# A change to a kernel

A Trainium2 kernel in raw Bass. Each change is traced through the code before it is run; then its result is given, and at the end why.

## The inputs

From the reference program:

~~~python
D_MODEL = 2048
BATCH = 1
SEQ = 256
DEPTH = 1
CTX_LEN = 256
GRID_W = 64
N_DIR = 2
D_MIX = D_MODEL
SSD_WIDTH = D_MIX // 2
GDN_WIDTH = D_MIX - SSD_WIDTH
SSD_HEAD_DIM = 64
SSD_HEADS = SSD_WIDTH // SSD_HEAD_DIM
SSD_GROUPS = 2
SSD_HEADS_PER_GROUP = SSD_HEADS // SSD_GROUPS
SSD_STATE = 128
SSD_CONV_DIM = SSD_WIDTH + 2 * SSD_GROUPS * SSD_STATE
GDN_HEAD_DIM = 128
GDN_HEADS = GDN_WIDTH // GDN_HEAD_DIM
GDN_CONV_DIM = 3 * GDN_WIDTH
CONV_K = 5
CHUNK = 128
EPS = 1e-6
OFF_XBC = D_MIX
OFF_DT = OFF_XBC + SSD_CONV_DIM
OFF_QKV = OFF_DT + N_DIR * SSD_HEADS
OFF_BETA = OFF_QKV + GDN_CONV_DIM
OFF_ALPHA = OFF_BETA + N_DIR * GDN_HEADS
IN_DIM = OFF_ALPHA + N_DIR * GDN_HEADS
DEPTH_2 = 2
ATTN_WIDTH = D_MODEL // 2
CONV_WIDTH = D_MODEL - ATTN_WIDTH
N_HEADS = 8
HEAD_DV = ATTN_WIDTH // N_HEADS
HEAD_DK = HEAD_DV // 2
N_CONV_GROUPS = 8
CONV_K_2 = 3
D_FF = 4 * D_MODEL
NUM_BUCKETS = 32
MAX_DISTANCE = 128
MAX_EXACT = NUM_BUCKETS // 2
Q_BLOCK = 128
NEG = -1e30
def setup_inputs(seed=0):
    out = dict(first_inputs(seed))
    for name, value in second_inputs(seed + 1).items():
        if name != "x":
            out[name + "_2"] = value
    return out
def setup_inputs(seed=0):
    import zlib
    import numpy as np
    out = dict(_drawn_inputs(seed))
    spreads = {}
    factors = {'conv_ssd_b': 4.064,
     'ssd_d': 2.739,
     'gdn_norm_w': 3.864,
     'q_norm_g_2': 7.083,
     'k_norm_g_2': 5.802,
     'lambda_q1_2': 2.673,
     'subln_g_2': 4.763}
    for name, (base, spread) in spreads.items():
        noise = np.random.default_rng([zlib.crc32(name.encode()), seed]).standard_normal(out[name].shape)
        drawn = base * np.exp(spread * noise) if base else spread * noise
        out[name] = jnp.asarray(drawn.astype(out[name].dtype))
    for name, factor in factors.items():
        out[name] = (out[name] * factor).astype(out[name].dtype)
    return out
~~~

## The kernel

This version passes the check below. Parts that the changes do not touch are left out, as marked.

~~~python
import math
import numpy as np
import concourse.bass as bass
from concourse import mybir
from contextlib import ExitStack
F32 = mybir.dt.float32
F32R = mybir.dt.float32r
ACT = mybir.ActivationFunctionType
ALU = mybir.AluOpType
AX = mybir.AxisListType
ds = bass.ds
P = 128
D = 2048
KT = D // P
L = 256
T = 512
C = T // P
ROW = 64
HG = 8
# ... lines 20 to 24 left out
LEVELS = 7
PACKED = 5
B32 = 32
# ... lines 28 to 35 left out
U_SMALL = 48 - N_GATE
U_GDN = U_SMALL + 1
U_BC = U_GDN + 4 * HG
U_SSD = U_BC + 4
# ... lines 40 to 45 left out
RAW = 4
# ... lines 47 to 52 left out
NATIVE = tuple(n for n in range(U_SMALL) if n % 4 == 2)
SPLIT = [n for n in range(U_SMALL + SPL) if n not in NATIVE]
# ... lines 55 to 57 left out
N_CONST = KEEP + (6 + 2 * LEVELS) * P
# ... lines 59 to 61 left out
                  ("conv_gdn", 24 * TAPS), ("sign", 1), ("dt_bias", 1), ("a_log", 1), ("mul", 1), ("skip", TS),
                  ("ssd_norm", TS), ("gdn_norm", 1), ("attn_norm", LAYERS * KT), ("mlp_norm", LAYERS * KT),
                  ("conv2", LAYERS * HEADS * 3), ("qg", LAYERS), ("kg", LAYERS), ("subln", LAYERS),
                  ("lam", LAYERS * 4 * DK)):
    PAR[_name] = (_at, _w)
    _at += _w
# ... lines 68 to 75 stand in the diff
MLP_ORDER = (("up", 0), ("up", 1), ("down", 0), ("up", 2), ("down", 1), ("up", 3), ("down", 2), ("down", 3))
ORDER = (("up", 0), ("up", 1), ("down", 0), ("up", 2), ("down", 1), ("up", 3), ("down", 2), ("down", 3))
KINDS_G = ("raw", "cum", "beta", "kb", "end", "dec")
KINDS_S = ("raw", "cum", "dt", "dte", "dec")
ORDER = ((2, 3, 0, 1), (3, 2, 1, 0))
def constants():
    i, j = np.arange(P)[:, None], np.arange(P)[None, :]
    out = np.zeros((P, N_CONST), np.float32)
    def put(name, k, a):
        at = CONST[name] + k * P
        out[:, at:at + P] = a
# ... lines 87 to 92 left out
    for d in range(2):
        le = i <= j if d == 0 else i >= j
        lt = j < i if d == 0 else j > i
        put("tri", d, le)
        put("pos", d, np.where(lt, 0.0, BIG))
# ... lines 98 to 113 stand in the diff
    n = np.maximum(dist, 0)
    exact = BUCKETS // 2
    nf = np.maximum(n, exact).astype(np.float32)
    ratio = np.log(nf / np.float32(exact)) / np.float32(math.log(128 / exact))
    large = exact + (ratio * np.float32(BUCKETS - exact)).astype(np.int32)
    bucket = np.where(n < exact, n, np.minimum(large, BUCKETS - 1))
    bucket = np.where(dist < 0, BUCKETS, bucket)
    return (np.arange(BUCKETS + 1)[:, None] == bucket[None, :]).astype(np.float32)
def ada_group(g):
    return g // 2 + (4 if g % 2 == 0 else 0)
def stream_row(n):
    if not isinstance(n, int):
        return n + N_GATE
    if U_BC <= n < U_SSD:
        return U_BC + BC_ORDER[n - U_BC] + N_GATE
# ... lines 129 to 131 left out
class Unit:
    def __init__(self, c, i=0, groups=1):
        self.c, self.i, self.groups = c, i, groups
        self.n = c + i * (4 * groups)
        self.raw = c % RAW
        self.turn = c // RAW + i * groups
        self.bank = c % 2
        early = c < U_SMALL + SPL and c in SPLIT
        order = SPLIT.index(c) if early else c - len(NATIVE)
        self.slot = order % SPL
        self.split = self.n - (c - order) + 1
# ... lines 143 to 146 left out
    def ahead(self, k):
        return Unit(self.c + k, self.i, self.groups)
class Chain:
# ... lines 150 to 152 left out
        self.before, self.per = self.base + self.n, per
        self.base, self.n = i * per + (self.before - start * per), 0
    def end(self, turns):
        assert self.n == self.per, f"{self.n} counted instructions in a turn, not {self.per}"
        self.base, self.n = self.before + turns * self.per, 0
    def add(self, instruction):
        instruction.then_inc(self.sem, 1)
        self.n += 1
        return self.base + self.n
    def wait(self, at=None):
        self.eng.wait_ge(self.sem, self.base + self.n if at is None else at)
    def link(self, instruction):
        self.add(instruction)
        self.wait()
def build(nc, stream, x_dram, const_dram, bucket_dram, par_dram, rel_dram, out_dram, scratch):
    ctx = ExitStack()
    with ctx:
# ... lines 170 to 173 left out
        def put(name, cols, dt=F32, at=None):
            if at is None:
                at = top["at"]
                top["at"] = at + 4 * cols
            assert at + 4 * cols <= 4 * 53200, (name, at + 4 * cols - 4 * 53200)
            assert at % 32 == 0, (name, at)
            return nc.alloc_sbuf_tensor_at(name, [P, cols], dt, offset=ARENA0 + at)
# ... lines 181 to 225 left out
        g_L = put("g_L", 8 * P)
        g_M = [put(f"g_M{j}", 8 * P) for j in range(2)]
        g_X = put("g_X", 8 * P)
        g_X32, g_U32, g_T32 = (g_X[:, k * 8 * B32:(k + 1) * 8 * B32] for k in range(3))
        g_U = put("g_U", 8 * P)
        g_T = put("g_T", 8 * P)
# ... lines 232 to 255 left out
        turned = put("turned", KT * L, at=shared)
        h_lo = put("h_lo", KT * L, F32R)
        mo = put("mo", KT * L, at=shared + 4 * KT * L)
        bias = put("bias", 2 * HEADS * L, at=4 * (RAW * D + 2 * SPL * D + SKEW + KT * L))
# ... lines 260 to 262 left out
        gate_raw = [put(f"gate_raw{k}", D, at=4 * (RAW * D + 2 * SPL * D + SKEW + KT * T + KT * L + k * D)) for k in range(2)]
# ... lines 264 to 280 left out
        psum = [ctx.enter_context(nc.psum_tensor(f"bank{k}", [P, 512], F32)) for k in range(8)]
        def K(name, k=0, w=P):
            at = CONST[name] + k * P
            return keep[:, at:at + w] if at < KEEP else masks[:, at - KEEP:at - KEEP + w]
# ... lines 285 to 287 left out
        IDENT, ONES = K("ident"), K("ones")
        EPS_C, QS_C, ONE_C, ZERO_C = (cols[:, k:k + 1] for k in range(4))
        raw_ready = [sem(f"raw_ready{r}") for r in range(RAW)]
        ld_x = [sem(f"ld_x{r}") for r in range(4)]
        gate_in = [sem(f"gate_in{r}") for r in range(2)]
        hi_ready, lo_ready, unit_done = sem("hi_ready"), sem("lo_ready"), sem("unit_done")
        names = """ld_par ld_masks ld_rel cols_set c_silu c_ready sq0 sq0_used x_sq x_sq_used ss1 rs1_ready coef_set shift_set
# ... lines 295 to 301 stand in the diff
            rel_mm rel_copy rel_out x_loaded ss_mm rs_ready h_hi_ready h_ready2 lam_e lam_d qk_f32 qk_sq rs_qk
            qk_ready qk_ss score_mm v_ready vt_mm vt_ready sc_ready p_exp p_ready pt_mm pt_ready
            av_mm av_sq av_ss av_rs attn_f32 attn_hi conv_f32 conv_hi yt_ready sx_upd relu_ready sq_relu hi_relu
            mlp_ready x_final out_done rel_set bias_ready dve_own act_own pool_own""".split()
        S = {n: sem(n) for n in names}
        def split_act(act, u):
            act.wait_ge(raw_ready[u.raw], (u.turn + 1) * 16)
            if u.frees is not None:
                act.wait_ge(unit_done, u.frees)
            act.copy(w_hi[u.slot][:], raw[u.raw][:]).then_inc(hi_ready, 1)
        def split_dve(dve, u):
            dve.wait_ge(hi_ready, u.split)
            dve.tensor_tensor(w_lo[u.slot][:], raw[u.raw][:], w_hi[u.slot][:], ALU.subtract).then_inc(lo_ready, 1)
        def unit_mm(pe, u, hi, lo, n, comes=None, order=None, part=(0, KT)):
            if part[0] == 0:
                pe.wait_ge(lo_ready, u.split)
# ... lines 318 to 336 left out
        def d3(ap, n):
            return ap.rearrange("p (a b) -> p a b", b=n)
        def rows4(ap):
            return ap.rearrange("p (r w) -> p r w", w=ROW + 2)[:, :, 0:ROW]
        def half_blocks(ap, level, d, which):
            w = 1 << level
            k = (d == 0) == (which == "new")
            return ap.rearrange("p (m two w) -> p m two w", two=2, w=w)[:, :, int(k)]
        def bc(ap2, n):
            return ap2.unsqueeze(2).broadcast_to([P, ap2.shape[1], n])
        def over(ap2, n):
            return ap2.unsqueeze(1).broadcast_to([P, n, ap2.shape[1]])
        block = ctx.enter_context(nc.Block())
        def tiles(eng, g, per, body, own=None):
            if g == 0:
# ... lines 352 to 356 left out
                if own:
                    own.end(2)
# ... lines 359 to 361 left out
        def pairs(eng, head, per=0, own=None):
# ... lines 363 to 369 left out
            if own:
                own.end(HEADS // 2 - 1)
        @block.sync
        def _(sp):
            def load(n, r):
                at = stream_row(n)
                sp.dma_start(raw[r][:], stream[ds(at, 1) if not isinstance(at, int) else slice(at, at + 1)]
                             .rearrange("a p m -> p (a m)")).then_inc(raw_ready[r], 16)
            def free(n):
                if n in NATIVE:
                    sp.wait_ge(unit_done, n + 1)
                else:
                    sp.wait_ge(lo_ready, Unit(n).split)
            for n in range(RAW):
                load(n, n)
            for r in range(4):
                sp.dma_start(d3(xr[:, r * 4 * T:(r + 1) * 4 * T], T),
                             x_dram[r * 512:(r + 1) * 512, :].rearrange("(k p) t -> p k t", p=P)).then_inc(ld_x[r], 16)
            for n in range(RAW, U_SMALL + RAW):
                free(n - RAW)
                load(n, n % RAW)
            for begin, end in ((U_SMALL // RAW + 1, U_BC // RAW), ((U_LAYER + 12) // RAW, N_SEQ // RAW)):
                with sp.Fori(begin, end) as i:
                    for r in range(RAW):
                        sp.wait_ge(lo_ready, i * RAW + (r - RAW + 1 - len(NATIVE)))
                        load(i * RAW + r, r)
                if end == U_BC // RAW:
                    for n in range(end * RAW, (U_LAYER + 12) // RAW * RAW):
                        sp.wait_ge(lo_ready, n - RAW + 1 - len(NATIVE))
                        load(n, n % RAW)
                        if n == U_WOUT + 9:
                            sp.wait_ge(S["y_ready"], 4)
                            sp.dma_start(d3(x_res[:], L), x_dram[:, 0:L].rearrange("(k p) t -> p k t", p=P)).then_inc(S["x_loaded"], 16)
                        if n == U_LAYER + 7:
                            sp.wait_ge(S["flip_read"], 8)
                            sp.dma_start(scratch[1], bias[:]).then_inc(S["rel_out"], 16)
            for n in range(N_SEQ // RAW * RAW, N_SEQ):
                sp.wait_ge(lo_ready, n - RAW + 1 - len(NATIVE))
                load(n, n % RAW)
            for q in range(4):
                sp.wait_ge(S["x_final"], 4 * (q + 1))
                sp.dma_start(out_dram[q * 512:(q + 1) * 512, :].rearrange("(k p) t -> p k t", p=P),
                             d3(x_res[:, q * 4 * L:(q + 1) * 4 * L], L)).then_inc(S["out_done"], 16)
            sp.wait_ge(S["out_done"], 64)
            sp.wait_ge(S["rel_out"], 32)
        @block.gpsimd
        def _(pool):
# ... lines 417 to 431 left out
            with pool.Fori(0, HG) as i:
                pool.wait_ge(S["tok_used"], i + 1)
# ... lines 434 to 445 left out
            pool.dma_start(d3(turned[:], L), bass.AP(scratch[0].tensor, 0, [[1, P], [DIST, 2 * HEADS], [1, L]])
# ... lines 447 to 450 left out
            own.link(pool.memset(n_acc[:], 0.0))
# ... lines 452 to 482 left out
        def _(pe):
            mm = pe.matmul
            def each(bank, pairs, w=P, at=0):
                for n, (lhs, rhs) in enumerate(pairs):
                    last = mm(psum[bank][:, at + n * w:at + (n + 1) * w], lhs, rhs, start=True, stop=True)
                return last
# ... lines 489 to 492 left out
            def blocks(buf, d, n=4):
                return [buf[:, (d * n + c) * P:(d * n + c + 1) * P] for c in range(n)]
# ... lines 495 to 497 left out
            mm(psum[5][0:16, 0:DIST], relb[0:BUCKETS + 1, :], onehot[0:BUCKETS + 1, :], start=True, stop=True).then_inc(S["rel_mm"], 1)
            def squares():
                pe.wait_ge(S["sq0_used"], KT)
                mm(psum[4][:], ONES, rs1[:], start=True, stop=True).then_inc(S["ss1"], 1)
# ... lines 502 to 517 left out
            def halves(u, out, q):
                for w, ready in ((w_hi, hi_ready), (w_lo, lo_ready)):
                    pe.wait_ge(ready, u.split)
                    for k in range(4):
                        m = mm(out[0:4, :], c4[:, (q * 4 + k) * 4:(q * 4 + k) * 4 + 4], w[u.slot][:, k * 512:(k + 1) * 512],
                               start=(q + k == 0 and w is w_hi), stop=(q * 4 + k == 15 and w is w_lo))
                m.then_inc(unit_done, 1)
            for g in range(2 * PAIRS):
                for q in range(4):
                    u = Unit(4 * g + q)
                    (native if u.n in NATIVE else halves)(u, psum[6 + g % 2], q)
                    if u.n == RAW + 1:
# ... lines 530 to 533 left out
            def first_unit(j, k0=0, k1=KT):
                unit_mm(pe, Unit(U_GDN + j), u_hi3, u_lo3, T if j in (1, 2) else L, part=(k0, k1))
# ... lines 536 to 539 left out
            turn(2, [sm_e[:, c * P:(c + 1) * P] for c in range(C)]).then_inc(S["sm_turned"], 1)
# ... lines 541 to 543 left out
            log = d3(tm[:], P)[:, :, 0:48]
            for d in range(2):
                mm(d3(psum[3][:, d * 192:d * 192 + 192], 48), K("tri", d), log, start=True, stop=True)
            mm(d3(psum[4][:, 0:192], 48), ONES, log, start=True, stop=True).then_inc(S["sm_sums"], 1)
            first_unit(2)
            first_unit(3)
            def head(i):
                def ahead(j, k0, k1):
                    unit_mm(pe, Unit(U_GDN + 4 + j, i), u_hi3, u_lo3, T if j in (1, 2) else L, part=(k0, k1))
                pe.wait_ge(S["gw_ready"], i + 1)
                for d in range(2):
                    m = each(6 + d, [(g_w[:, d * 4 + c:d * 4 + c + 1].broadcast_to([P, P]), K("tri", d)) for c in range(C)])
                m.then_inc(S["g_rows"], 1)
                pe.wait_ge(S["sq_ready"], i + 1)
                mm(psum[2][:], ONES, g_X[:, 0:T], start=True, stop=True)
                mm(psum[3][:, 0:L], ONES, g_X[:, T:T + L], start=True, stop=True).then_inc(S["g_ss"], 1)
                ahead(0, 0, KT)
                pe.wait_ge(S["kn_ready"], i + 1)
                kn = [g_k[:, c * P:(c + 1) * P] for c in range(C)]
                each(2, [(k, k) for k in kn]).then_inc(S["gram"], 1)
                each(3, [(kn[c], g_q[:, c * P:(c + 1) * P]) for c in range(2)]).then_inc(S["gram"], 1)
                ahead(1, 0, 8)
                pe.wait_ge(S["u32_set"], i + 1)
                ahead(1, 8, 9)
                def tiles32(bank, w, lhs, rhs):
                    for b in range(8):
                        for g in range(P // B32):
# ... lines 571 to 614 stand in the diff
                        b = d * 4 + c
                        if step:
                            pe.wait_ge(S["s_ready"], i * 6 + (2 * (step - 1) + d + 2))
                            mm(psum[2 + d][:, P:2 * P], kn[c], g_S[:, d * P:(d + 1) * P], start=True, stop=True
                               ).then_inc(S["ks_mm"], 1)
                        if step >= 2:
                            a = d * 2 + c
# ... lines 622 to 628 stand in the diff
                        if step:
                            pe.wait_ge(S["r_ready"], i * 6 + (2 * (step - 1) + d + 2))
                            r = g_r[:, d * P:(d + 1) * P]
                        else:
# ... lines 633 to 639 stand in the diff
                        pe.wait_ge(S["vn_ready"], i * 8 + (2 * step + d + 1))
                        v = g_vn[:, d * P:(d + 1) * P]
                        if step < 3:
                            mm(psum[2 + d][:, 0:P], g_ke[:, b * P:(b + 1) * P], v, start=True, stop=True).then_inc(S["s_mm"], 1)
                        if step >= 2:
                            a = d * 2 + c
                            m = mm(psum[4][:, c * P:(c + 1) * P], v, g_A[:, a * P:(a + 1) * P],
                                   start=False, stop=(step == 3), skip_group_check=True)
                m.then_inc(S["o_mm"], 1)
                pe.wait_ge(S["osq_ready"], i + 1)
                mm(psum[5][:, 0:L], ONES, g_X[:, 0:L], start=True, stop=True).then_inc(S["oss"], 1)
# ... lines 651 to 657 left out
            for g in range(2):
                m = turn(2 + g, [s_bt[:, g * T + c * P:g * T + (c + 1) * P] for c in range(C)])
            for g in range(2):
                m = each(4, [(s_bt[:, g * T + c * P:g * T + (c + 1) * P], s_ct[:, g * L + c * P:g * L + (c + 1) * P])
# ... lines 662 to 664 left out
            def group_sums(g):
                pe.wait_ge(S["grp_sq"], g + 1)
                for k in range(4):
                    m = mm(psum[5][:, 0:L], ONES, s_sq[:, k * L:(k + 1) * L], start=(k == 0), stop=(k == 3))
                m.then_inc(S["grp_ss"], 1)
            for t in range(TS):
# ... lines 671 to 674 left out
                for d in range(2):
                    m = each(3 + d, [(s_w[:, d * 8 + e:d * 8 + e + 1].broadcast_to([P, P]), K("tri", d))
# ... lines 677 to 679 left out
                turn(2, [s_x[t % 2][:, c * P:(c + 1) * P] for c in range(C)]).then_inc(S["s_tok"], 1)
# ... lines 681 to 688 left out
                for d in range(2):
                    m = each(5 + d, [(s_btok[:, g * T + c * P:g * T + (c + 1) * P],
# ... lines 691 to 719 left out
            def flip(k):
                if k >= 5:
                    pe.wait_ge(S["flip_read"], k - 4)
                mm(psum[2 + k % 5][:], K("flip"), turned[:, k * 512:(k + 1) * 512], start=True, stop=True).then_inc(S["flip_mm"], 1)
# ... lines 724 to 758 left out
            for l in range(LAYERS):
# ... lines 760 to 771 left out
                def squares_sum(i, j):
                    pe.wait_ge(S["av_sq"], at(i, j))
                    mm(psum[7][:, L:2 * L], ONES, b_os[:], start=True, stop=True).then_inc(S["av_ss"], 1)
                def head(i, j):
# ... lines 776 to 788 left out
                    mm(psum[2][:], K("blk"), b_qs[:], start=True, stop=True).then_inc(S["qk_ss"], 1)
# ... lines 790 to 793 left out
                    for m_ in range(2):
                        rows = slice(m_ * DK, (m_ + 1) * DK)
                        mm(psum[3 + m_][:, 0:L], b_qk[rows, P:L], b_qk[rows, L:2 * L], start=True, stop=True)
                        m = mm(psum[3 + m_][:, L:L + P], b_qk[rows, 0:P], b_qk[rows, L:L + P], start=True, stop=True)
# ... lines 798 to 803 left out
                for step in (turn_p, p_times_v, squares_sum):
                    step(HEADS // 2 - 1, 1)
# ... lines 806 to 829 left out
        def _(act):
            own = Chain(act, S["act_own"])
            f = act.activation
            def root(out, in_, tmp, scale, last, bias=None):
                own.link(f(tmp, in_, ACT.Ln, bias=EPS_C, scale=scale))
# ... lines 835 to 841 stand in the diff
                m = act.copy(rows4(g_pad[j][:, 2:PADW]), d3(bank[:, 0:L], ROW))
# ... lines 843 to 849 stand in the diff
                m = f(d3(out[:, 0:L], ROW), rows4(g_acc[j][:, 0:264]), ACT.Silu)
                if j:
                    m = f(out[:, L:T], g_acc[j][:, 264:520], ACT.Silu)
                return m
            def squared():
                f(g_X[:, 0:T], g_k[:], ACT.Square)
                f(g_X[:, T:T + L], g_q[:], ACT.Square).then_inc(S["sq_ready"], 1)
            def head(i, more):
                u = Unit(U_GDN, i)
# ... lines 859 to 861 left out
                act.copy(gate, psum[z.bank][:, 0:L])
# ... lines 863 to 865 left out
                own.link(f(g_M[0][:, 0:T], psum[2][:], ACT.Ln, bias=EPS_C))
                f(g_M[0][:, T:T + L], g_M[0][:, T:T + L], ACT.Exp, bias=QS_C, scale=-0.5)
                f(g_M[0][:, 0:T], g_M[0][:, 0:T], ACT.Exp, scale=-0.5).then_inc(S["gr_ready"], 1)
                split_act(act, z.ahead(2))
                act.wait_ge(S["dpre"], i + 1)
                f(g_L[:], g_L[:], ACT.Exp, scale=-1.0)
                f(g_A[:], g_A[:], ACT.Exp)
                f(g_qd[:, 0:L], psum[6][:, 0:L], ACT.Exp)
# ... lines 874 to 895 stand in the diff
                        for b in range(8):
                            k = kind * 8 + b
                            m = act.mul(out[:, b * P:(b + 1) * P], psum[bank][:, b % 4 * P:(b % 4 + 1) * P], g_w[:, k:k + 1])
                        if level == 4:
                            m.then_inc(S["tok_used"], 1)
                act.wait_ge(S["aq_ready"], i + 1)
                for step in range(4):
                    for d in range(2):
                        act.wait_ge(S["vn_mm"], i * 8 + (2 * step + d + 1))
                        act.copy(g_vn[:, d * P:(d + 1) * P], psum[6 + d][:, 0:P]).then_inc(S["vn_ready"], 1)
                    if more and step in (0, 1):
                        silu(i, 1, 2 * step)
                    if step == 2:
                        f(gate, gate, ACT.Silu)
                act.wait_ge(S["o_mm"], i + 1)
                f(g_X[:, 0:L], psum[4][:, 0:L], ACT.Square).then_inc(S["osq_ready"], 1)
# ... lines 912 to 918 left out
                if not more:
                    act.wait_ge(S["conv_done"], i * 3 + 4)
                    padded(Unit(U_BC + 3), 0)
            act.wait_ge(S["cols_set"], 1)
            act.wait_ge(S["ld_par"], 32)
            own.link(f(cs[:], par("c", 0, 2 * KT), ACT.Silu))
            act.copy(d3(c4[:], 4)[:, :, 0:2], d3(cs[:], 2)).then_inc(S["c_silu"], 1)
            for n in range(RAW):
                if n not in NATIVE:
                    split_act(act, Unit(n))
# ... lines 929 to 937 left out
            def modulation_row(g):
                act.wait_ge(unit_done, 4 * g + 4)
                act.copy(mrow[g % 2][0:4, :], psum[6 + g % 2][0:4, :]).then_inc(S["mrow_ready"], 1)
            def high(k):
                act.wait_ge(S["u_f32"], k + 1)
                act.wait_ge(S["shift_set"], k // 4 + 1)
                for v in range(2):
                    x = slice(k * T + v * L, k * T + (v + 1) * L)
# ... lines 946 to 972 left out
            act.copy(tm[:], psum[2][:]).then_inc(S["tm_ready"], 1)
# ... lines 974 to 992 left out
            def x_padded(u):
# ... lines 994 to 996 left out
                act.copy(s_pad[:, PADW:PADW + L], bank[:, L:T]).then_inc(S["sx_pad"], 1)
# ... lines 998 to 1022 left out
            act.copy(s_cb[:], psum[4][:]).then_inc(S["bc_tok"], 1)
# ... lines 1024 to 1030 left out
            def y_high(q):
                act.copy(a_hi[:, q * 1024:(q + 1) * 1024], x_res[:, q * 1024:(q + 1) * 1024]).then_inc(S["y_hi"], 1)
            for g in range(2):
                def tile(i, t, more):
                    act.wait_ge(S["s_pre"], i * 2 + (t + 1))
                    f(s_M[:], s_M[:], ACT.Exp)
                    f(s_C[:, 0:T], psum[3][:], ACT.Exp)
                    f(s_C[:, T:2 * T], psum[4][:], ACT.Exp).then_inc(S["s_exp"], 1)
                    if t == 4:
                        group_squares(0)
                    if t == 5:
                        group_root(0)
                    if more:
                        x_padded(Unit(U_SSD + 2 * t + 1, i))
                        x_silu(i, t + 1)
                        z_silu(i, t, Unit(U_SSD + 2 * t + 2, i))
                    else:
                        z_silu(i, t, Unit(U_SSD + 2 * t + 1, i))
# ... lines 1049 to 1080 left out
            def flipped(k):
                act.wait_ge(S["flip_mm"], k + 1)
                act.copy(bias[:, k * 512:(k + 1) * 512], psum[2 + k % 5][:]).then_inc(S["flip_read"], 1)
# ... lines 1084 to 1098 left out
            for l in range(LAYERS):
# ... lines 1100 to 1113 left out
                def pt_copy(i, j):
                    act.wait_ge(S["pt_mm"], at(i, j))
                    act.copy(b_pt[:], psum[6][:, 0:3 * P]).then_inc(S["pt_ready"], 1)
                def conv_high(i, j):
                    act.wait_ge(S["conv_f32"], at(i, j))
                    act.copy(a_hi[:, ds(i * (2 * L) + (HEADS + j) * L, L)], b_co[:]).then_inc(S["conv_hi"], 1)
# ... lines 1120 to 1125 left out
                def av_hi(i, j):
                    act.wait_ge(S["attn_f32"], at(i, j))
                    act.copy(a_hi[:, ds(i * (2 * L) + j * L, L)], b_o[:]).then_inc(S["attn_hi"], 1)
                def head(i, j):
# ... lines 1130 to 1148 left out
                    act.copy(b_vt[:], psum[5][:, 0:L]).then_inc(S["vt_ready"], 1)
# ... lines 1150 to 1165 left out
                for kind, q in MLP_ORDER:
                    def turn_(i, j):
                        u = Unit(c + j, i)
                        if kind == "up":
# ... lines 1170 to 1173 left out
                            act.copy(a_hi[:, ds(tile, L)], hbuf[:, (2 + j % 2) * L:(3 + j % 2) * L]).then_inc(S["hi_relu"], 1)
# ... lines 1175 to 1181 left out
        def _(dve):
            own = Chain(dve, S["dve_own"])
            tt, ts, stt = dve.tensor_tensor, dve.tensor_scalar, dve.scalar_tensor_tensor
# ... lines 1185 to 1200 left out
            tt(d3(c4[:], 4)[:, :, 2:4], d3(cs[:], 2), d3(c4[:], 4)[:, :, 0:2], ALU.subtract).then_inc(S["c_ready"], 1)
            dve.wait_ge(S["rel_mm"], 1)
            dve.tensor_copy(by_dist[0:16, :], psum[5][0:16, 0:DIST]).then_inc(S["rel_copy"], 1)
            def square_sum():
                for k in range(KT):
                    dve.wait_ge(S["sq0"], k + 1)
                    sq = xsq[:, (k % 2) * T:(k % 2 + 1) * T]
                    if k:
                        dve.wait_ge(S["sq0_used"], k)
                        tt(rs1[:], rs1[:], sq, ALU.add).then_inc(S["sq0_used"], 1)
                    else:
                        dve.tensor_copy(rs1[:], sq).then_inc(S["sq0_used"], 1)
            def coefs(p):
                dve.wait_ge(S["ada_cols"], 2 * p + 1)
                x = slice(32 + 8 * p, 40 + 8 * p)
                tt(d3(mods[:, x], 2), d3(psum[3][:, x], 2), bc(par("b_ada", 16 + 4 * p, 4), 2), ALU.add).then_inc(S["coef_set"], 1)
# ... lines 1217 to 1219 left out
            def shifts(p):
                dve.wait_ge(S["ada_cols"], 2 * p + 2)
                x = slice(8 * p, 8 * p + 8)
                tt(d3(mods[:, x], 2), d3(psum[5][:, x], 2), bc(par("b_ada", 4 * p, 4), 2), ALU.add).then_inc(S["shift_set"], 1)
# ... lines 1224 to 1272 left out
            tt(gend[:], gtot[:], gcum[:], ALU.subtract).then_inc(S["sm_cum"], 1)
# ... lines 1274 to 1297 left out
            dve.memset(g_r[:, P:2 * P], 0.0).then_inc(S["tok_used"], 1)
# ... lines 1299 to 1305 left out
            def head(i, more):
                u = Unit(U_GDN, i)
                dve.wait_ge(S["g_rows"], i + 1)
                for d in range(2):
                    for c in range(C):
                        b = (d * 4 + c) * P
                        stt(g_L[:, b:b + P], psum[6 + d][:, c * P:(c + 1) * P], col(1, d, c), K("pos", d), ALU.subtract, ALU.add)
                for d in range(2):
                    for c in range(2):
                        b = (d * 2 + c) * P
                        m = stt(g_A[:, b:b + P], psum[6 + d][:, c * P:(c + 1) * P], col(1, d, c), K("neg", d), ALU.subtract, ALU.add)
                m.then_inc(S["dpre"], 1)
                dve.wait_ge(S["gr_ready"], i + 1)
                tt(g_q[:], g_q[:], g_M[0][:, T:T + L], ALU.mult)
                tt(g_k[:], g_k[:], g_M[0][:, 0:T], ALU.mult).then_inc(S["kn_ready"], 1)
                split_dve(dve, u.ahead(5))
                dve.wait_ge(S["dexp"], i + 1)
                dve.wait_ge(S["gram"], i * 2 + 1)
                def decays(d):
                    for c in range(C):
                        b = (d * 4 + c) * P
                        m = stt(g_L[:, b:b + P], psum[2][:, c * P:(c + 1) * P], col(2, d, c), g_L[:, b:b + P], ALU.mult, ALU.mult)
                    return own.add(m)
                def half3(a, d):
                    return d3(a[:, d * 512:d * 512 + 512], P)
                def with_one(d):
                    return own.add(tt(half3(g_L, d), half3(g_L, d), over(IDENT, 4), ALU.add))
                def packed_mask(level):
                    at = CONST["level"] - KEEP
                    m = masks[:, at:at + 2 * LEVELS * P].rearrange("p (d r) -> p d r", d=2)[:, :, level * B32:(level + 1) * B32]
                    return m.unsqueeze(2).broadcast_to([P, 2, 4, B32])
                def packed(a):
                    return a.rearrange("p (d c j) -> p d c j", d=2, j=B32)
                def first_t32():
                    full = g_L[:].rearrange("p (d c j) -> p d c j", d=2, j=P)
                    for g in range(P // B32):
                        r = slice(g * B32, (g + 1) * B32)
                        m = tt(packed(g_T32)[r], full[r, :, :, r], packed_mask(0)[r], ALU.mult)
                    return own.add(m)
                def blocks32_to_full(out, src, d):
                    o = out[:, d * 512:d * 512 + 512].rearrange("p (c g j) -> p c g j", g=4, j=B32)
                    x = d3(src[:, d * P:(d + 1) * P], B32).unsqueeze(2).broadcast_to([P, 4, 4, B32])
                    k = d3(K("level", 2), B32).unsqueeze(1).broadcast_to([P, 4, 4, B32])
                    return tt(o, x, k, ALU.mult)
                l0 = decays(0)
                l1 = decays(1)
                own.wait(l0)
                with_one(0)
                own.wait(l1)
                own.wait(with_one(1))
# ... lines 1356 to 1371 stand in the diff
                            tt(g_A[:, d * L:(d + 1) * L], g_A[:, d * L:(d + 1) * L], psum[3][:, 0:L], ALU.mult)
                        for d in range(2):
                            m = tt(g_qd[:, d * L:(d + 1) * L], g_qd[:, d * L:(d + 1) * L], g_q[:], ALU.mult)
                        m.then_inc(S["aq_ready"], 1)
                    if level in SPLIT_AT:
                        split_dve(dve, u.ahead(SPLIT_AT[level]))
                    if level in CONV_AT:
                        (conv_head if more else conv_bc)(i, 1, CONV_AT[level])
# ... lines 1380 to 1395 stand in the diff
                        if step == 0:
                            m = dve.tensor_copy(s, add)
                        else:
                            m = stt(s, s, col(5, d, ORDER[d][step]), add, ALU.mult, ALU.add)
                        m.then_inc(S["s_ready"], 1)
                    for d in range(2):
                        c = ORDER[d][step + 1]
                        b = (d * 4 + c) * P
                        dve.wait_ge(S["ks_mm"], i * 6 + (2 * step + d + 1))
# ... lines 1405 to 1408 left out
                own.link(stt(g_vn[:], psum[4][:, 0:L], par("gdn_norm"), g_M[0][:, L:2 * L], ALU.mult, ALU.mult))
                z = x_res[:, ds(i * L + HG * L, L)]
                tt(z, z, g_vn[:], ALU.mult).then_inc(S["head_done"], 1)
# ... lines 1412 to 1414 left out
            split_dve(dve, Unit(U_GDN + 4))
# ... lines 1416 to 1419 left out
            own.end(HG - 1)
# ... lines 1421 to 1431 left out
            def y_low(q, n):
                dve.wait_ge(S["y_hi"], n)
                x = slice(q * 1024, (q + 1) * 1024)
                tt(a_lo[:, x], x_res[:, x], a_hi[:, x], ALU.subtract).then_inc(S["y_ready"], 1)
            conv_tile(0, 0)
            dve.wait_ge(S["bc_tok"], 1)
            for g in range(2):
                def tile(i, t, more):
                    u = Unit(U_SSD + 2 * t, i)
                    dve.wait_ge(S["s_rows"], i * 2 + (t + 1))
                    for d in range(2):
                        for e in range(4):
                            b = (d * 4 + e) * P
                            k = 16 + d * 8 + e
                            m = stt(s_M[:, b:b + P], psum[3 + d][:, e * P:(e + 1) * P], s_w[:, k:k + 1], K("neg", d),
# ... lines 1447 to 1461 left out
                    for n in (1, 2):
                        own.wait()
# ... lines 1464 to 1491 left out
                    tt(z, z, s_y[:], ALU.mult).then_inc(S["tile_done"], 1)
# ... lines 1493 to 1502 left out
            dve.tensor_reduce(small[:, 16:20], d3(b_s[:, 0:4 * DK], DK), AX.X, ALU.add).then_inc(S["lam_d"], 1)
# ... lines 1504 to 1539 left out
            for k in range(KT):
                own.wait()
# ... lines 1542 to 1544 left out
                tt(x, x, hbuf[:, (k % 4) * L:(k % 4 + 1) * L], ALU.add).then_inc(S["sx_upd"], 1)
# ... lines 1546 to 1552 left out
            for l in range(LAYERS):
# ... lines 1554 to 1560 left out
                def conv_low(i, j):
                    dve.wait_ge(S["conv_hi"], at(i, j))
                    y = ds(i * (2 * L) + (HEADS + j) * L, L)
                    tt(a_lo[:, y], b_co[:], a_hi[:, y], ALU.subtract).then_inc(S["yt_ready"], 1)
                def attn_low(i, j):
                    dve.wait_ge(S["attn_hi"], at(i, j))
                    y = ds(i * (2 * L) + j * L, L)
                    tt(a_lo[:, y], b_o[:], a_hi[:, y], ALU.subtract).then_inc(S["yt_ready"], 1)
                def head(i, j):
# ... lines 1570 to 1603 left out
                    own.wait()
# ... lines 1605 to 1624 left out
                    tt(b_co[:], b_co[:], b_gb[:], ALU.mult).then_inc(S["conv_f32"], 1)
# ... lines 1626 to 1707 left out
        at, w = PAR[name]
# ... lines 1709 to 1749 left out
~~~

## The check

Each version is built for the chip and then run in the instruction-level simulator with its race detector on. The run must end, and the outputs must be finite and agree with the reference within bounds. A version can fail by a data race, a semaphore race, a deadlock, NaN or inf, wrong values, a read of memory that it has not written, or a refusal by the build. The simulator fills memory that was never written with NaN and refuses most reads of bytes that still belong to an earlier tile. The race detector takes semaphore waits and drains, with what follows from them, as order. Queue order serves between TensorE's matmuls and transposes, except in the row-tile case below; on another engine it does not order a compute instruction's write after an earlier compute instruction's read, whatever the distance. It also counts as data races, when nothing orders them, two engines on one PSUM bank and 32-partition quadrant, reads included; two matmuls from different row tiles of one tiling mode into one bank and quadrant; and two Pool instructions in which different Q7 cores both read or both write the same 16 partitions, the cores being counted from each operand's start partition. A wait on an engine's compute instruction covers its earlier compute instructions. Most reads of SBUF or PSUM bytes last written under another tensor's name are refused, padding included.

## Change 1, to the kernel above

~~~diff
--- before.py
+++ after.py
@@ -68,8 +68,9 @@
 N_PAR = _at
 PADW = 4 * (ROW + 2) + 2
 PADT = PADW + L + 2
-FILL_X = (None, (1, 9, 11), (1, 13, 15), (2, 1, 3), (2, 5, 7))
-FILL_U = (None, ((1, 11, 13),), ((1, 15, KT), (2, 0, 1)), ((2, 3, 5),), ((2, 7, 11),))
+FILL_X = (None, (1, 9, 11), (1, 13, 15), (2, 1, 3), (2, 5, 7), (2, 10, 12), (3, 0, 2))
+FILL_U = (None, ((1, 11, 13),), ((1, 15, KT), (2, 0, 1)), ((2, 3, 5),), ((2, 7, 10),), ((2, 12, KT),), ((3, 2, 3),))
+FILL_STEP = ((None, (3, 4)), ((4, 5), (5, 7)), ((7, 8), (8, 10)), ((10, 11), (11, 13)))
 SPLIT_AT = {2: 6, 5: 7}
 CONV_AT = {3: 0, 4: 1, 6: 2}
 FILL = {5: (2, 11, KT), 6: (3, 0, 2)}
@@ -98,16 +99,14 @@
         put("neg", d, np.where(le, 0.0, -BIG))
         for level in range(LEVELS):
             s = 1 << level
-            turned_mask = d if level == 0 else 1 - d
-            a, b = (i, j) if (d if level >= PACKED else turned_mask) == 0 else (j, i)
+            a, b = (i, j) if (d if level == 0 else 1 - d) == 0 else (j, i)
             off = (a // (2 * s) == b // (2 * s)) & (a // s % 2 == 1) & (b // s % 2 == 0)
-            mask = (i == j) - 1.0 * off
-            if level >= PACKED:
-                put("level", d * LEVELS + level, mask)
-            else:
+            if level < PACKED:
                 at = CONST["level"] + d * LEVELS * P + level * B32
-                out[:, at:at + B32] = np.tile(mask[0:B32, 0:B32], (P // B32, 1))
+                out[:, at:at + B32] = np.tile(((i == j) - 1.0 * off)[0:B32, 0:B32], (P // B32, 1))
         put("level", d * LEVELS + 2, i // B32 == j // B32)
+        put("level", d * LEVELS + 3, -1.0)
+        put("level", d * LEVELS + 4, -1.0)
     return out
 def bucket_rows():
     dist = 255 - np.arange(DIST)
@@ -295,7 +294,7 @@
             gate_used gate_mm mo_sq mo_sq_used
             mrow_ready ada_cols u_f32 u_hi u_ready sm_lin sm_soft sm_mul sm_beta sm_turned tm_ready sm_sums
             sm_cum sm_exp left pads_set pad_ready conv_done gw_ready g_rows g_ss sq_ready gr_ready kn_ready gram ks_mm r_ready
-            dpre dexp tok_used aq_ready x_mm xp_ready u32_set x32_mm x32_ready full_u uu_mm ut_ready nw_mm
+            dpre dexp tok_used aq_ready u32_set x32_mm x32_ready full_u uu_mm ut_ready nw_mm
             vn_mm vn_ready s_mm s_ready o_mm osq_ready oss o_rs head_done bc_ready b_turned
             bc_tok sx_pad sx_conv sx_ready sw_ready s_rows s_tok s_pre s_exp s_de_ready s_mc_ready st_mm h_ready
             y_mm z_ready scaled tile_done grp_sq grp_ss grp_rs y_hi y_ready gw_late acc_ready turned_ready flip_mm flip_read
@@ -571,44 +570,68 @@
                             r = slice(g * B32, (g + 1) * B32)
                             last = mm(psum[bank][r, b * w:(b + 1) * w], lhs(r, g, b), rhs(r, b), start=True, stop=True)
                     return last
-                for level in range(1, PACKED):
-                    tiles32(4, B32, lambda r, g, b: g_L[r, b * P + g * B32:b * P + (g + 1) * B32],
-                            lambda r, b: g_U32[r, b * B32:(b + 1) * B32]).then_inc(S["x32_mm"], 1)
+                def within32(level):
+                    return tiles32(4, B32, lambda r, g, b: g_L[r, b * P + g * B32:b * P + (g + 1) * B32],
+                                   lambda r, b: g_U32[r, b * B32:(b + 1) * B32])
+                def within32_new(level):
+                    return tiles32(6, B32 // 2, lambda r, g, b: g_T32[r, b * B32:(b + 1) * B32],
+                                   lambda r, b: half_blocks(g_X32[r, b * B32:(b + 1) * B32], level, b // 4, "new"))
+                def quarters32():
+                    for c in range(C):
+                        for g in (0, 2, 1, 3):
+                            b, o = (g % 2) * 4 + c, slice((g ^ 1) * B32, (g ^ 1) * B32 + B32)
+                            last = mm(psum[4][g * B32:(g + 1) * B32, c * B32:(c + 1) * B32], g_L[o, b * P + g * B32:b * P + (g + 1) * B32],
+                                      g_U32[o, b * B32:(b + 1) * B32], start=True, stop=True)
+                    return last
+                def quarters32_new():
+                    for c in range(C):
+                        x = slice(c * B32, (c + 1) * B32)
+                        for g in (0, 2, 1, 3):
+                            r, b = slice(g * B32, (g + 1) * B32), (g % 2) * 4 + c
+                            last = mm(psum[6][r, x], g_T32[r, b * B32:(b + 1) * B32], g_X32[r, x], start=True, stop=True)
+                        for g in (0, 3):
+                            r, o, b = slice(g * B32, (g + 1) * B32), slice((g ^ 1) * B32, (g ^ 1) * B32 + B32), (g % 2) * 4 + c
+                            last = mm(psum[5][o, x], g_X32[r, x], g_T32[r, b * B32:(b + 1) * B32],
+                                      start=True, stop=True)
+                    return last
+                def halves64():
+                    for c in range(C):
+                        for d in range(2):
+                            r, o, at = slice(d * 64, d * 64 + 64), slice(64 - d * 64, P - d * 64), (d * 4 + c) * P
+                            last = mm(psum[4][r, L + c * 64:L + (c + 1) * 64], g_L[o, at + d * 64:at + d * 64 + 64],
+                                      g_U[o, at + 64 - d * 64:at + P - d * 64], start=True, stop=True)
+                    return last
+                def halves64_new():
+                    for c in range(C):
+                        for d in range(2):
+                            r, at = slice(d * 64, d * 64 + 64), (d * 4 + c) * P + d * 64
+                            last = mm(psum[6][r, L + c * 64:L + (c + 1) * 64], g_T[r, at:at + 64], g_X32[r, c * 64:(c + 1) * 64],
+                                      start=True, stop=True)
+                    return last
+                for level in range(1, LEVELS):
+                    m = within32(level) if level < PACKED else quarters32() if level == PACKED else halves64()
+                    m.then_inc(S["x32_mm"], 1)
                     j, k0, k1 = FILL_X[level]
                     ahead(j, k0, k1 - 1)
                     if level == 2:
                         pe.wait_ge(S["aq_ready"], i + 1)
                         turn(2, kn).then_inc(S["nw_mm"], 1)
                         turn(3, [g_v[:, c * P:(c + 1) * P] for c in range(C)]).then_inc(S["nw_mm"], 1)
-                    pe.wait_ge(S["x32_ready"], i * 4 + level)
+                    pe.wait_ge(S["x32_ready"], i * 6 + level)
+                    if level == 6:
+                        pe.wait_ge(S["ut_ready"], i * 8 + 6)
                     ahead(j, k1 - 1, k1)
-                    tiles32(6, B32 // 2, lambda r, g, b: g_T32[r, b * B32:(b + 1) * B32],
-                            lambda r, b: half_blocks(g_X32[r, b * B32:(b + 1) * B32], level, b // 4, "new")
-                            ).then_inc(S["uu_mm"], 1)
+                    m = within32_new(level) if level < PACKED else quarters32_new() if level == PACKED else halves64_new()
+                    m.then_inc(S["uu_mm"], 1)
                     for j, k0, k1 in FILL_U[level][:-1]:
                         ahead(j, k0, k1)
                     j, k0, k1 = FILL_U[level][-1]
                     ahead(j, k0, k1 - 1)
-                    if level < PACKED - 1:
+                    if level < 6:
                         pe.wait_ge(S["ut_ready"], i * 8 + level)
+                    if level == 6:
+                        pe.wait_ge(S["tok_used"], i + 2)
                     ahead(j, k1 - 1, k1)
-                for level in range(PACKED, LEVELS):
-                    for d in range(2):
-                        if level == PACKED:
-                            pe.wait_ge(S["full_u"], i * 2 + (d + 1))
-                        else:
-                            pe.wait_ge(S["ut_ready"], i * 8 + (4 + d + 1))
-                        each(4 + d, zip(blocks(g_L, d), blocks(g_U, d))).then_inc(S["x_mm"], 1)
-                    ahead(*FILL[level])
-                    if level == 5:
-                        pe.wait_ge(S["tok_used"], i + 2)
-                    for d in range(2):
-                        pe.wait_ge(S["xp_ready"], i * 4 + (2 * (level - PACKED) + d + 1))
-                        m = each(6 + d, [(t, half_blocks(x, level, d, "new")) for t, x in zip(blocks(g_T, d), blocks(g_X, d))], w=64)
-                        if level == 5:
-                            m = each(2 + d, [(x, half_blocks(t, level, d, "old"))
-                                             for t, x in zip(blocks(g_T, d), blocks(g_X, d))], w=64)
-                        m.then_inc(S["uu_mm"], 1)
                 for step in range(4):
                     for d in range(2):
                         c = ORDER[d][step]
@@ -622,7 +645,7 @@
                             mm(psum[4][:, c * P:(c + 1) * P], g_S[:, d * P:(d + 1) * P], g_qd[:, a * P:(a + 1) * P],
                                start=(step == 2 and d == 0), stop=False, skip_group_check=True)
                     if step:
-                        ahead(3, 3 * step + 1, 3 * step + 2)
+                        ahead(3, *FILL_STEP[step][0])
                     for d in range(2):
                         c = ORDER[d][step]
                         b = d * 4 + c
@@ -633,7 +656,7 @@
                             pe.wait_ge(S["ut_ready"], i * 8 + (6 + d + 1))
                             r = g_vb[:, b * P:(b + 1) * P]
                         mm(psum[6 + d][:, 0:P], g_U[:, b * P:(b + 1) * P], r, start=True, stop=True).then_inc(S["vn_mm"], 1)
-                    ahead(3, 3 * step + 2, 3 * step + 4)
+                    ahead(3, *FILL_STEP[step][1])
                     for d in range(2):
                         c = ORDER[d][step]
                         b = d * 4 + c
@@ -835,7 +858,9 @@
                 f(out, tmp, ACT.Exp, bias=ZERO_C if bias is None else bias, scale=-0.5).then_inc(S[last], 1)
             act.dma_start(keep[:], const_dram[:, 0:KEEP]).then_inc(S["ld_par"], 16)
             act.dma_start(pars[:, 0:N_PAR], par_dram).then_inc(S["ld_par"], 16)
-            def padded(u, j):
+            def quarter(a, g, d):
+                return d3(a[g * B32:(g + 1) * B32, d * 512:d * 512 + 512], P)[:, :, (g ^ 1) * B32:(g ^ 1) * B32 + B32]
+            def padded(u, j, split=True):
                 v = u.ahead(j)
                 act.wait_ge(unit_done, v.n + 1)
                 bank = psum[v.bank]
@@ -843,7 +868,8 @@
                 if j:
                     m = act.copy(g_pad[j][:, PADW:PADW + L], bank[:, L:T])
                 m.then_inc(S["pad_ready"], 1)
-                split_act(act, v.ahead(2))
+                if split:
+                    split_act(act, v.ahead(2))
             def silu(i, k, j):
                 out = (g_q, g_k, g_v)[j]
                 act.wait_ge(S["conv_done"], i * 3 + (k * 3 + j + 1))
@@ -874,22 +900,30 @@
                 f(g_qd[:, L:2 * L], psum[7][:, 0:L], ACT.Exp).then_inc(S["dexp"], 1)
                 padded(u.ahead(4), 0)
                 for level in range(1, LEVELS):
+                    act.wait_ge(S["uu_mm"], i * 6 + level)
                     if level < PACKED:
-                        act.wait_ge(S["uu_mm"], i * 8 + level)
                         for d in range(2):
                             m = act.copy(half_blocks(g_U32[:, d * P:(d + 1) * P], level, d, "new"),
                                          d3(psum[6][:, d * 64:(d + 1) * 64], 1 << level))
                         m.then_inc(S["ut_ready"], 1)
+                    elif level == PACKED:
+                        act.wait_ge(S["full_u"], i * 2 + 1)
+                        for g in (2, 1, 0, 3):
+                            m = act.copy(quarter(g_U, g, g % 2), d3(psum[6][g * B32:(g + 1) * B32, 0:P], B32))
+                        m.then_inc(S["ut_ready"], 1)
+                        act.wait_ge(S["full_u"], i * 2 + 2)
+                        for g in (1, 2):
+                            m = act.copy(quarter(g_T, g, 1 - g % 2), d3(psum[5][g * B32:(g + 1) * B32, 0:P], B32))
+                        m.then_inc(S["ut_ready"], 1)
+                        padded(u.ahead(4), 2, False)
                     else:
                         for d in range(2):
-                            act.wait_ge(S["uu_mm"], i * 8 + (4 + 2 * (level - PACKED) + d + 1))
-                            half = slice(d * 512, d * 512 + 512)
-                            m = act.copy(half_blocks(g_U[:, half], level, d, "new"), d3(psum[6 + d][:, 0:L], 1 << level))
-                            if level == 5:
-                                m = act.copy(half_blocks(g_T[:, half], level, d, "old"), d3(psum[2 + d][:, 0:L], 1 << level))
-                            m.then_inc(S["ut_ready"], 1)
-                    if level in (2, 5):
-                        padded(u.ahead(4), 1 if level == 2 else 2)
+                            r = slice(d * 64, d * 64 + 64)
+                            half = d3(g_U[r, d * 512:d * 512 + 512], P)[:, :, 64 - d * 64:P - d * 64]
+                            act.copy(half, d3(psum[6][r, L:2 * L], 64)).then_inc(S["ut_ready"], 1)
+                        split_act(act, u.ahead(8))
+                    if level == 2:
+                        padded(u.ahead(4), 1)
                     if level in (3, 4):
                         out, kind, bank = ((g_ke, 3, 2), (g_vb, 2, 3))[level - 3]
                         act.wait_ge(S["nw_mm"], i * 2 + (level - 2))
@@ -1356,16 +1390,18 @@
                 own.wait(first_t32())
                 dve.transpose(g_U32, g_T32).then_inc(S["u32_set"], 1)
                 for level in range(1, LEVELS):
+                    dve.wait_ge(S["x32_mm"], i * 6 + level)
                     if level < PACKED:
-                        dve.wait_ge(S["x32_mm"], i * 4 + level)
                         tt(packed(g_X32), packed(psum[4][:, 0:8 * B32]), packed_mask(level), ALU.mult).then_inc(S["x32_ready"], 1)
                     else:
-                        for d in range(2):
-                            dve.wait_ge(S["x_mm"], i * 4 + (2 * (level - PACKED) + d + 1))
-                            if level == PACKED and d == 1:
-                                own.wait(full_t)
-                            tt(half3(g_X, d), d3(psum[4 + d][:], P), over(K("level", (1 - d) * LEVELS + level), 4), ALU.mult
-                               ).then_inc(S["xp_ready"], 1)
+                        k, w = ((0, P), (L, L))[level - PACKED]
+                        tt(g_X32[:, 0:w], psum[4][:, k:k + w], K("level", 3, w), ALU.mult).then_inc(S["x32_ready"], 1)
+                    if level == PACKED:
+                        blocks32_to_full(g_U, g_U32, 0)
+                        blocks32_to_full(g_U, g_U32, 1).then_inc(S["full_u"], 1)
+                        own.wait(turned)
+                        full_t = own.add(blocks32_to_full(g_T, g_T32, 1))
+                        blocks32_to_full(g_T, g_T32, 0).then_inc(S["full_u"], 1)
                     if level == 1:
                         dve.wait_ge(S["gram"], i * 2 + 2)
                         for d in range(2):
@@ -1380,16 +1416,13 @@
                     if level < PACKED:
                         dve.wait_ge(S["ut_ready"], i * 8 + level)
                         if level == PACKED - 1:
-                            for d in range(2):
-                                blocks32_to_full(g_U, g_U32, d).then_inc(S["full_u"], 1)
-                            own.link(dve.transpose(g_T32, g_U32))
-                            blocks32_to_full(g_T, g_T32, 0)
-                            full_t = own.add(blocks32_to_full(g_T, g_T32, 1))
+                            turned = own.add(dve.transpose(g_T32, g_U32))
                         else:
                             dve.transpose(g_T32, g_U32)
                 for step in range(3):
                     if step == 0:
                         dve.wait_ge(S["gw_late"], i + 1)
+                        own.wait(full_t)
                     for d in range(2):
                         dve.wait_ge(S["s_mm"], i * 6 + (2 * step + d + 1))
                         s, add = g_S[:, d * P:(d + 1) * P], psum[2 + d][:, 0:P]
~~~

### Trace

1. The diff, hunk by hunk.
 - FILL_X and FILL_U gain entries for levels 5 and 6, and FILL_STEP is new.
 - constants(): "level" slots 5 and 6 are no longer written; slots 3 and 4 become -1.0; slot 2 and the packed masks stay.
 - Names: x_mm and xp_ready go.
 - PE: levels 5 and 6 become quarters32/quarters32_new and halves64/halves64_new, in banks 4, 5 and 6; x32_mm, x32_ready and uu_mm count six per head.
 - PE steps: the fill widths come from FILL_STEP.
 - ACT: a quarter helper, padded(..., split), copies at level 5 (two ut_ready increments) and level 6 (two increments), and split_act(u.ahead(8)) moved to level 6.
 - DVE: g_X32 is used at levels 5 and 6, the blocks32_to_full calls move to level 5, and own.wait(full_t) moves to step 0.

2. Do the fills still cover each unit once? Unit 1: 0-8, 8-9, 9-11, 11-13, 13-15, 15-16. Unit 2: 0-1, 1-3, 3-5, 5-7, 7-10, 10-12, 12-16. Unit 3: 0-2, 2-3, then 3-4, 4-5, 5-7, 7-8, 8-10, 10-11, 11-13. The old steps also ended at 13, so the remainder is unchanged. `ahead(3, 2, 2)` is empty, like the old `ahead(2, 0, 0)`.

3. Are the masks right? K("level", 3, 256) spans slots 3 and 4, both -1. Packed masks for levels 0 to 4 occupy columns 0 to 159 of each direction's area, in slots 0 and 1. Slot 2 is the block mask. Nothing overlaps, and slots 5 and 6 have no printed reader left.

4. Level 5 arithmetic, c=0. For g=0, o=1 and d=0: `g_L[o, ...]` is L10 (32x32) and g_U32[o] is U11, so bank 4 partitions 0-31 hold L10^T U11. DVE negates it. quarters32_new gives T00^T X = U00 X, which is U01. ACT writes it by quarter(g_U, 0, 0): rows 0-31, columns 32-63. In bank 5, g=0 gives X^T T00 at partitions 32-63, copied by quarter(g_T, 1, 0); g=3 gives d=1 at partitions 64-95, copied by quarter(g_T, 2, 1), columns 96-127. These are the two T quarters that level 6 reads: T[0:64, 0:64] for d=0 and T[64:128, 64:128] for d=1.

5. Level 6 arithmetic. d=0: L[64:128, 0:64]^T U[64:128, 64:128] lands in bank 4 partitions 0-63, columns 256-511. d=1: L[0:64, 64:128]^T U[0:64, 0:64] lands in partitions 64-127. DVE reads exactly columns 256 to 511, all written. The final product goes to bank 6 [r, 256:512], and ACT puts it at columns 64-127 for d=0 and 0-63 for d=1. The formula holds.

6. Row tiles. In quarters32, quadrant g is written only from row tile g^1; in quarters32_new, bank 6 quadrant g only from row tile g, bank 5 quadrant 1 only from tile 0 and quadrant 2 only from tile 3. In halves64 each half has one row tile. Between phases in bank 4 stand the x32_ready waits, and in bank 6 the ut_ready waits (i*8+4 before quarters32_new, i*8+5 before level 6). No two row tiles meet unordered.

7. Who makes the operands visible? g_U32 for quarters32: PE waited ut_ready i*8+4. g_T32: DVE's `turned` transpose precedes the x32_ready increment i*6+5, so that wait covers it. g_U for halves64: ACT waited full_u i*2+1, and PE waits ut_ready i*8+5. g_T for halves64_new: full_u i*2+2, then ut_ready i*8+6. DVE's level-6 rewrite of g_X32 waits x32_mm i*6+6, behind the PE reads of level 5. On DVE, `own.wait(turned)` orders the transpose before the g_T writes; as before, two own counts come from these instructions. These reads close on printed waits.

8. Counts for head 0: ut_ready is 1-4, then 5 and 6, then 7 and 8; x32_mm, x32_ready and uu_mm reach 6; full_u reaches 2. Head 7 waits from bases 56, 42 and 14 respectively. Deadlock? At level 5 ACT increments ut_ready twice before padded waits for unit 2. PE needs only ut_ready 5 to issue the last part of unit 2, so it proceeds. split_act for u+8 comes after ut_ready 8. Unit 3 is u+7, split by ACT at level 2 and by DVE at level 5, before PE's level-6 part 0. No cycle shows.

9. Bank 6 after level 6. Previously the results lay in `psum[6 + d]`, one bank for each direction. Now both directions lie in bank 6: ACT runs, for d=0 and then d=1, `act.copy(half, d3(psum[6][r, L:2 * L], 64)).then_inc(S["ut_ready"], 1)`. The d=0 copy reads partitions 0-63 and takes ut_ready to 7. The d=1 copy reads partitions 64-127 and takes it to 8. PE step 0 with d=0 does `pe.wait_ge(S["ut_ready"], i * 8 + (6 + d + 1))`, which is 7, then `mm(psum[6 + d][:, 0:P], ...)`: bank 6, all four quadrants. Is ACT's d=1 copy finished by then?

10. Candidates for an order between them. PE's wait for 7 covers the d=0 copy and what preceded it, not the next copy. The level-6 wait `tok_used >= i + 2` is met by the memset increment and ACT's level-4 increment for this head, so it names an earlier ACT instruction. The aheads between are `ahead(3, 2, 2)`, `ahead(3, 2, 3)` and `ahead(3, 3, 4)`; their parts do not start at 0, so unit_mm's printed lo_ready wait does not apply. At step 0 the `if step` waits are skipped, and vn_ready is waited only after both products. In the other direction, ACT's d=1 copy waits only uu_mm i*6+6, which precedes the product. Nothing printed orders the two.

11. Does it count although columns 0-127 and 256-511 are disjoint? The Trainium skill's PSUM page says any two engines on one bank and 32-partition quadrant collide whatever the columns. Quadrants 2 and 3 of bank 6 are shared by ACT's read and PE's write. For head 0 the wait value is 7 and the copy carries 8; the same recurs at every head.

12. Weighing. Algebra, masks, fills and counts hold. The fault found is the single-bank result paired with the old per-direction wait: PE's first vn product is free to write bank 6 while ACT still reads its upper half. It exists in every head and does not depend on data. The forecast is a data race in the form of a PSUM bank conflict.

Verdict before the run: it fails with a data race (chance of passing: 6 in 100).

### Result

The version failed with a data race.

~~~text
PsumBankConflict: PSUM bank conflict (core 0): PE WRITE(bank6) and the earlier Activation READ(bank6) both use PSUM bank 6, partitions 64-95, and nothing orders them: the earlier instruction is Activation instruction #163 and engine PE is only synchronized with Activation instructions through #162.
Prior Instruction I-11428 : ACT TensorCopy out=[dt.float32@g_U_105_set+66048:[[1024, 64], [128, 4], [1, 64]]] in=[dt.float32@bank6_set+33024:[[512, 64], [1, 256]]]  update:S[ut_ready]++1
Current Instruction I-2043 :  PE Matmult wait:S[ut_ready]>=R[PE_tmp_2040] out=[dt.float32@bank6_set:[[512, 128], [1, 128]]] in=[dt.float32@g_M1_103_set+256:[[1024, 128], [1, 128]], dt.float32@g_U_105_set+256:[[1024, 128], [1, 128]]] start_tensor_calc=True stop_tensor_calc=True tile_size=(128, 128) tile_position=(0, 0)  update:S[vn_mm]++1
~~~

## Trying a fix

Steps 9 to 11 of the trace found this fault. The instruction at ut_ready 7 is the copy for `d=0`; Activation #163 is the copy for `d=1`, which carries 8. The matmul into bank 6 has to wait for 8, since both directions now share that bank.

~~~diff
--- before.py
+++ after.py
@@ -654,5 +654,5 @@
                             r = g_r[:, d * P:(d + 1) * P]
                         else:
-                            pe.wait_ge(S["ut_ready"], i * 8 + (6 + d + 1))
+                            pe.wait_ge(S["ut_ready"], i * 8 + 8)
                             r = g_vb[:, b * P:(b + 1) * P]
                         mm(psum[6 + d][:, 0:P], g_U[:, b * P:(b + 1) * P], r, start=True, stop=True).then_inc(S["vn_mm"], 1)
~~~

Eight `ut_ready` increments per head make the new wait cover both level-6 copies before the first product writes bank 6. No count changes. ACT's copy for `d=1` needs only `uu_mm` at `i * 6 + 6`, already issued by PE, so no cycle arises. Banks 4 and 5 seem closed by `x32_ready` and the earlier `ut_ready` waits. The remaining risk is a second race or wrong value that this conflict hid, perhaps in left-out lines. Chance of passing: 86 in 100.

The patched version passed the check.

The run confirms that waiting for the second copy closes the conflict, and no second fault showed, though the patched version was not run on a chip. This is a cure: one count now covers every copy out of bank 6. It gives up the chance for the `d=0` product to start before the `d=1` copy ends. Using `psum[6 + d]` in `halves64_new` and in ACT's level-6 copy would be another place to mend.

## Why change 1 failed

The deciding rule is bank by quadrant, whatever the columns. It stands in the check's text and on the Trainium skill's PSUM page. Before the change the `d=1` result lay in `psum[6 + d]`, bank 7, so a wait for the first direction's copy sufficed.

A chip is at risk too: that page says that an overlapping TensorE write and ScalarE read raises `PSUM_COLLISION` and mostly returns wrong data.

The trace in hindsight. Steps 9 to 11 decided it, and they hold on the finding.

Step 10 has one false item. It says "The aheads between are `ahead(3, 2, 2)`, `ahead(3, 2, 3)` and `ahead(3, 3, 4)`". In step 0 the last stands after both vn products, so only the first two come between. The finding is unaffected.

The recounted fills, mask slots and head-7 bases 56, 42 and 14 hold. Step 10 relied on `unit_mm`, which is partly left out; the first result settles the missing order. The pass of the patched version supports the algebra and the counts in the simulator.

To carry over. When results that had one PSUM bank per direction are packed into one bank, check that each later write to that bank is ordered after the last copy out of every quadrant it covers, not only after the first direction's copy.
